# A change to a kernel

A Trainium2 kernel in raw Bass. Each change is traced through the code before it is run; then its result is given, and at the end why.

## The inputs

From the reference program:

~~~python
D_MODEL = 1024
BATCH = 1
SEQ = 512
DEPTH = 1
HEAD_DIM = 64
N_HEADS_MOBA = 8
N_HEADS_SWA = 8
N_KV_SWA = 2
N_HEADS = N_HEADS_MOBA + N_HEADS_SWA
MIX_WIDTH = N_HEADS * HEAD_DIM
W_MOBA = N_HEADS_MOBA * HEAD_DIM
W_SWA = N_HEADS_SWA * HEAD_DIM
W_SWA_KV = N_KV_SWA * HEAD_DIM
IN_COLS = 3 * W_MOBA + W_SWA + 2 * W_SWA_KV
IN_SPLITS = [W_MOBA, 2 * W_MOBA, 3 * W_MOBA, 3 * W_MOBA + W_SWA, 3 * W_MOBA + W_SWA + W_SWA_KV]
MOBA_BLOCK = 256
MOBA_TOPK = 3
MOBA_Q_CHUNK = 64
SWA_WINDOW = 128
SWA_BLOCK = 128
NUM_BUCKETS = 32
MAX_DISTANCE = 128
D_FF = 2816
RMS_EPS = 1e-6
FFN_RES_WEIGHT = 0.5
NEG = -1e30
kernel_name = "hymba_moba_swa_macaron_layer"
_drawn_inputs = setup_inputs
def setup_inputs(seed: int = 0) -> dict:
    key = jax.random.key(seed)
    ks = jax.random.split(key, 19)
    f32 = jnp.float32
    def gain(k, n):
        return 1.0 + 0.05 * jax.random.normal(k, (DEPTH, n), f32)
    def dense(k, fan_in, fan_out):
        return jax.random.normal(k, (DEPTH, fan_in, fan_out), f32) * fan_in ** -0.5
    return {
        "x": jax.random.normal(ks[0], (BATCH, SEQ, D_MODEL), f32),
        "ffn1_pre_g": gain(ks[1], D_MODEL),
        "ffn1_w_gate": dense(ks[2], D_MODEL, D_FF),
        "ffn1_w_up": dense(ks[3], D_MODEL, D_FF),
        "ffn1_w_down": dense(ks[4], D_FF, D_MODEL),
        "ffn1_post_g": gain(ks[5], D_MODEL),
        "mix_pre_g": gain(ks[6], D_MODEL),
        "w_in": dense(ks[7], D_MODEL, IN_COLS),
        "rel_bias": 0.5 * jax.random.normal(ks[8], (NUM_BUCKETS, N_HEADS), f32),
        "moba_out_g": gain(ks[9], W_MOBA),
        "swa_sinks": 0.5 * jax.random.normal(ks[10], (DEPTH, N_HEADS_SWA), f32),
        "swa_out_g": gain(ks[11], W_SWA),
        "w_out": dense(ks[12], MIX_WIDTH, D_MODEL),
        "mix_post_g": gain(ks[13], D_MODEL),
        "ffn2_pre_g": gain(ks[14], D_MODEL),
        "ffn2_w_gate": dense(ks[15], D_MODEL, D_FF),
        "ffn2_w_up": dense(ks[16], D_MODEL, D_FF),
        "ffn2_w_down": dense(ks[17], D_FF, D_MODEL),
        "ffn2_post_g": gain(ks[18], D_MODEL),
    }
def setup_inputs(seed=0):
    import zlib
    import numpy as np
    out = dict(_drawn_inputs(seed))
    spreads = {}
    factors = {'swa_sinks': 8.0, 'ffn2_post_g': 3.67}
    for name, (base, spread) in spreads.items():
        noise = np.random.default_rng([zlib.crc32(name.encode()), seed]).standard_normal(out[name].shape)
        drawn = base * np.exp(spread * noise) if base else spread * noise
        out[name] = __import__('jax').numpy.asarray(drawn.astype(out[name].dtype))
    for name, factor in factors.items():
        out[name] = (out[name] * factor).astype(out[name].dtype)
    return out
~~~

## The kernel

This version passes the check below. Parts that the changes do not touch are left out, as marked.

~~~python
import math
from contextlib import ExitStack
import numpy as np
import concourse.bass as bass
from concourse import mybir
ALU = mybir.AluOpType
ACT = mybir.ActivationFunctionType
F32 = mybir.dt.float32
F32R = mybir.dt.float32r
BF16 = mybir.dt.bfloat16
P = 128
D = 1024
T = 512
F = 2816
KD = D // P
NT = T // P
NF = F // P
HD = 64
W_MOBA = 512
W_SWA = 512
BUCKETS = 32
MAX_DISTANCE = 128
WINDOW = 128
EPS = 1e-6
NEG = -1e30
BIG = 3.0e38
SCALE = HD ** -0.5
RING = 4
UP1 = 0
DOWN1 = UP1 + 2 * NF
IN = DOWN1 + NF
OUT = IN + 18
UP2 = OUT + D // P
DOWN2 = UP2 + 2 * NF
PANELS = DOWN2 + NF
LEAD = 2
PAIRS = 4
UNITS = 16
DRAIN = 3
AT_SQUARE, AT_NORMALISE, AT_TURN, AT_SPLIT = (11, 12, 13, 14), (12, 14, 15, 16), (14, 16, 17, 18), (14, 17, 18, 19)
SPLIT_AT = (1, 5, 9, 13)
LAST_SPLIT_AT = (1, 3, 5, 8)
TAB = 640
def bucket_ranges():
    exact = BUCKETS // 2
    def bucket(n):
        if n < exact:
            return n
        large = exact + int(np.float32(np.log(np.float32(n) / np.float32(exact)) / np.float32(math.log(MAX_DISTANCE / exact)))
                            * np.float32(BUCKETS - exact))
        return min(large, BUCKETS - 1)
    of = [bucket(n) for n in range(T)]
    return [(of.index(b), T - of[::-1].index(b)) for b in range(BUCKETS)]
def build(nc, x, ffn1_pre_g, ffn1_w_gate, ffn1_w_up, ffn1_w_down, ffn1_post_g, mix_pre_g, w_in, rel_bias,
          moba_out_g, swa_sinks, swa_out_g, w_out, mix_post_g, ffn2_pre_g, ffn2_w_gate, ffn2_w_up,
          ffn2_w_down, ffn2_post_g, out):
    ctx = ExitStack()
    with ctx:
        def sb(name, shape, dt=F32, scope=ctx):
            return scope.enter_context(nc.sbuf_tensor(name, shape, dt))
        def sem(name):
            return ctx.enter_context(nc.semaphore(name))
        ps = ctx.enter_context(nc.psum_tensor("ps", [P, 8, 512], F32))
        xres = sb("xres", [P, NT, D])
        xT_hi = sb("xT_hi", [P, KD, T], F32R)
        xT_lo = sb("xT_lo", [P, KD, T], F32R)
# ... lines 67 to 73 left out
        xn = sb("xn", [P, 2, D])
        tmp = sb("tmp", [P, D])
        junk = sb("junk", [P, 2, D], BF16)
        ident = sb("ident", [P, P])
        expo = sb("expo", [P, 2])
        ssy = sb("ssy", [P, 12])
        msy = sb("msy", [P, 12])
        rsy = sb("rsy", [P, 12])
        ssx = sb("ssx", [P, 12])
        msx = sb("msx", [P, 12])
# ... lines 84 to 91 left out
        with ExitStack() as only_ffn:
            hT = sb("hT", [P, NF, T], F32, only_ffn)
            hs_hi = sb("hs_hi", [P, RING, T], F32R, only_ffn)
            hs_lo = sb("hs_lo", [P, RING, T], F32R, only_ffn)
        ksT = sb("ksT", [P, T])
        vs = sb("vs", [P, NT, P])
        vT = sb("vT", [P, T])
        qs, qm, km = sb("qs", [P, T]), sb("qm", [P, T]), sb("km", [P, T])
        vm = sb("vm", [P, NT, P])
        bias_s = sb("bias_s", [P, 2, 2 * P])
# ... lines 102 to 111 left out
        PITCH = 24 * TAB
        scratch = nc.dram_tensor("bias_rows", (P * PITCH,), F32, kind="Internal").ap()
# ... lines 114 to 117 left out
        raw_loaded = [sem(f"raw_loaded{s}") for s in range(RING)]
        hi_ready, lo_ready, panel_used = sem("hi_ready"), sem("lo_ready"), sem("panel_used")
        silu_done, h_done = sem("silu_done"), sem("h_done")
        hs_hi_ready, hs_lo_ready = sem("hs_hi_ready"), sem("hs_lo_ready")
        y_done, ssy_done, rsy_done = sem("y_done"), sem("ssy_done"), sem("rsy_done")
        branch_done, x_ready = sem("branch_done"), sem("x_ready")
        ssx_done, rsx_done, xn_ready = sem("ssx_done"), sem("rsx_done"), sem("xn_ready")
        xT_in_psum, xT_hi_ready, xT_lo_ready = sem("xT_in_psum"), sem("xT_hi_ready"), sem("xT_lo_ready")
        const_ready, pool_step, ident_ready = sem("const_ready"), sem("pool_step"), sem("ident_ready")
        ms_done = sem("ms_done")
        rows_ready, rows_stored = sem("rows_ready"), sem("rows_stored")
        nsink_ready = sem("nsink_ready")
        ks_ready, vs_ready, vT_ready, turned_values = sem("ks_ready"), sem("vs_ready"), sem("vT_ready"), sem("turned_values")
        qs_ready, qm_ready, km_ready, vm_ready = sem("qs_ready"), sem("qm_ready"), sem("km_ready"), sem("vm_ready")
        bias_s_loaded, bias_m_loaded, sink_ready = sem("bias_s_loaded"), sem("bias_m_loaded"), sem("sink_ready")
        scores_done, logits_done, exp_done = sem("scores_done"), sem("logits_done"), sem("exp_done")
        pT_in_psum, pT_by_act, pT_by_dve = sem("pT_in_psum"), sem("pT_by_act"), sem("pT_by_dve")
        pv_done, rinv_done, att_done = sem("pv_done"), sem("rinv_done"), sem("att_done")
        ssa_done, rsa_done, an_ready = sem("ssa_done"), sem("rsa_done"), sem("an_ready")
        aT_in_psum, aT_hi_ready, aT_lo_ready = sem("aT_in_psum"), sem("aT_hi_ready"), sem("aT_lo_ready")
        out_stored = sem("out_stored")
        dve_held = sem("dve_held")
        def bank2(tok):
            return ps[:, 2 * tok:2 * tok + 2, :].rearrange("p b n -> p (b n)")
        def att_cols(h):
            return slice(W_MOBA, D) if h < NT else slice(0, W_MOBA)
        def att_bank(h):
            return 1 if h < NT else 6 + h % 2
        def unit(k):
            win, e, qt = k < 8, k // 4 % 2, k % 4
            return win, e, qt, list(range(max(qt - 1, 0), qt + 1)) if win else list(range(qt + 1))
        def lagging(i, k, lag):
            return (i, k - lag) if k >= lag else (i - 1, k - lag + UNITS)
        def has_lagging(k, lag, first):
            return k - lag < UNITS and (k >= lag or not first)
        def wait_loaded(eng, c, i=0):
            n = c // RING + i + 1
            if c % RING == 0 and c >= IN:
                n = n + (c // RING + i - IN // RING if c < UP2 else UP2 // RING - 1 - IN // RING)
            eng.wait_ge(raw_loaded[c % RING], 16 * n)
        def wait_split(eng, c, i=0):
            eng.wait_ge(hi_ready, c + 4 * i + 1)
            eng.wait_ge(lo_ready, c + 4 * i + 1)
        def stationary_weights(c):
            return [w[:, c % RING, :].rearrange("p (k f) -> p k f", f=P) for w in (w_hi, w_lo)]
        block = ctx.enter_context(nc.Block())
        def hold_here(eng, counter):
            eng.sem_inc(counter, 1)
        @block.sync
        def _(sp):
            def load_x(t):
                sp.dma_start(xres[:, t, :], x[0, t * P:(t + 1) * P, :]).then_inc(x_loaded[t], 16)
            def wait_free(c, i):
                sp.wait_ge(lo_ready, c + 4 * i - RING + 1)
            def column_panel(c, i, w, col, free=True):
                if free:
                    wait_free(c, i)
                sp.dma_start(raw[:, c % RING, :].rearrange("p (k f) -> p k f", f=P),
                             w[0, :, bass.ds(col, P)].rearrange("(k p) f -> p k f", p=P)) \
                    .then_inc(raw_loaded[c % RING], 16)
            def row_panel(c, i, w, row):
                wait_free(c, i)
                parts = 2 if c % RING == 0 and IN <= c < UP2 else 1
                for n in range(parts):
                    cols = slice(n * (D // parts), (n + 1) * (D // parts))
                    sp.dma_start(raw[:, c % RING, cols], w[0, bass.ds(row, P), cols]).then_inc(raw_loaded[c % RING], 16)
            def up_panels(base, w_gate, w_up):
                if base == 0:
                    for j in range(RING):
                        load_x(j)
                        if j % 2 == 0:
                            continue
                        for p in (j - 1, j):
                            column_panel(p, 0, (w_gate, w_up)[p % 2], p // 2 * P, free=False)
                with sp.Fori(1 if base == 0 else 0, NF // 2) as i:
                    for j in range(RING):
                        column_panel(base + j, i, (w_gate, w_up)[j % 2], (2 * i + j // 2) * P)
            def down_panels(base, w):
                for d in range(2):
                    row_panel(base + d, 0, w, d * P)
                with sp.Fori(0, (NF - 2) // RING) as i:
                    for j in range(RING):
                        row_panel(base + 2 + j, i, w, (2 + 4 * i + j) * P)
# ... lines 201 to 219 left out
            for t in range(NT):
                sp.wait_ge(x_ready, 9 + t)
                sp.dma_start(out[0, t * P:(t + 1) * P, :], xres[:, t, :]).then_inc(out_stored, 16)
            sp.wait_ge(out_stored, 16 * NT)
        @block.gpsimd
        def _(pool):
            def gain(dst, src, done, c0=0, n=D):
                pool.dma_start(dst[:, c0:c0 + n], src.to_broadcast([P, n])).then_inc(done, 16)
# ... lines 228 to 234 left out
            def inverse_rms(ss, ms, rs, done, scale):
                eps = EPS * (4 if scale == 4.0 / D else 1)
                nc.gpsimd.tensor_scalar(ms, ss, scale, eps, ALU.mult, ALU.add).then_inc(ms_done, 1)
                n_ms[0] += 1
                pool.wait_ge(ms_done, n_ms[0])
                nc.gpsimd.tensor_tensor(rs, ms, expo[:, 0:ms.shape[1]], ALU.pow).then_inc(done, 1)
            def pre(n):
                pool.wait_ge(ssx_done, n + 1)
                inverse_rms(ssx[:, n:n + 1], msx[:, n:n + 1], rsx[:, n:n + 1], rsx_done, 1.0 / D)
            def of_att(h):
                pool.wait_ge(ssa_done, h + 1)
                inverse_rms(ssa[:, h:h + 1], msa[:, h:h + 1], rsa[:, h:h + 1], rsa_done, 1.0 / W_MOBA)
            def post(m, scale):
                pool.wait_ge(ssy_done, m + 1)
                inverse_rms(ssy[:, m:m + 1], msy[:, m:m + 1], rsy[:, m:m + 1], rsy_done, scale)
            for t in range(NT):
# ... lines 251 to 259 left out
            pool.wait_ge(small_loaded, 48)
            nc.gpsimd.tensor_scalar(nsink[:, :], sinks[:, :], -1.0, None, ALU.mult).then_inc(nsink_ready, 1)
            for b, (first, end) in enumerate(bucket_ranges()):
                nc.gpsimd.tensor_copy(rows[:, :, T - end:T - first],
# ... lines 264 to 274 left out
            for t in range(NT):
                post(t, 4.0 / D)
                pre(4 + t)
            pool.wait_ge(branch_done, 4)
            gain(g_b, mix_post_g, gain_b)
            pool.wait_ge(xn_ready, 8)
# ... lines 281 to 298 left out
            def two_rows(offset, pitch, n):
                return skewed[:, bass.ds(offset, 2 * pitch)].rearrange("q (e r) -> q e r", e=2)[:, :, 0:n]
# ... lines 301 to 311 left out
        def _(pe):
            def three_passes(dst, a, b, start, stop):
                nc.tensor.matmul(dst, a[0], b[0], start=start, stop=False)
                nc.tensor.matmul(dst, a[0], b[1], start=False, stop=False)
                return nc.tensor.matmul(dst, a[1], b[0], start=False, stop=stop)
            def columns_product(c, bank, ks=range(KD), tokens=slice(0, T)):
                w = stationary_weights(c)
                for k in ks:
                    last = three_passes(ps[:, bank, tokens], [v[:, k, :] for v in w],
                                        [xT_hi[:, k, tokens], xT_lo[:, k, tokens]], k == 0, k == KD - 1)
                return last
            def first_panels(c, banks, n):
                for half in range(2):
                    pe.wait_ge(xT_hi_ready, 2 * (n + 2 * half + 2))
                    pe.wait_ge(xT_lo_ready, 2 * (n + 2 * half + 2))
                    for j in range(RING):
                        if half == 0:
                            wait_split(pe, c + j)
                        last = columns_product(c + j, banks[j], tokens=slice(T // 2 * half, T // 2 * (half + 1)))
                        if half == 1:
                            last.then_inc(panel_used, 1)
                        elif j in (0, 2):
                            transposes(n + 2 + j // 2)
            def up_tile(base, i, t):
                before = 0 if base == UP1 else NF
                pe.wait_ge(h_done, before + 2 * i + t - 1)
                for side in range(2):
                    wait_split(pe, base + 2 * t + side, i)
                    columns_product(base + 2 * t + side, 2 * side + t).then_inc(panel_used, 1)
            def up(base, n):
                first_panels(base, (0, 2, 1, 3), n)
                with pe.Fori(1, NF // 2) as i:
                    for t in range(2):
                        up_tile(base, i, t)
            def row_products(c, act_hi, act_lo, tok, start, stop, halves=(0, 1)):
                lhs = [act_hi[:, tok * P:(tok + 1) * P], act_lo[:, tok * P:(tok + 1) * P]]
                for half in halves:
                    cols = slice(512 * half, 512 * half + 512)
                    last = three_passes(ps[:, 2 * tok + half, :], lhs,
                                        [w_hi[:, c % RING, cols], w_lo[:, c % RING, cols]], start, stop)
                return last
            def down_panel(base, d, i=0, start=False):
                c = base + d
                wait_split(pe, c, i)
                n = (0 if base == DOWN1 else NF) + d + 4 * i + 1
                pe.wait_ge(hs_hi_ready, n)
                pe.wait_ge(hs_lo_ready, n)
                for tok in (2, 3, 0, 1):
                    if start and tok == 0:
                        pe.wait_ge(h_done, NF if base == DOWN1 else 2 * NF)
                    last = row_products(c, hs_hi[:, d % RING, :], hs_lo[:, d % RING, :], tok, start, False)
                last.then_inc(panel_used, 1)
            def transposes(n):
                tok = n % NT
                pe.wait_ge(xn_ready, n + 1)
                for k in range(KD):
                    last = nc.tensor.transpose(ps[:, 2 * tok + k // 4, k % 4 * P:(k % 4 + 1) * P],
                                               xn[:, n % 2, k * P:(k + 1) * P], ident[:, :])
                last.then_inc(xT_in_psum, 1)
            def last_rows(c0, acts, chain, staged=None):
                for tok in range(NT):
                    for j in range(RING):
# ... lines 374 to 380 left out
                        if tok == NT - 1:
                            last.then_inc(panel_used, 1)
                        elif j == RING - 1:
                            last.then_inc(y_done, 1)
                        if chain is not None and tok >= 2 and j == 1:
                            transposes(chain + tok - 2)
            def down(base, chain):
                for d in range(2):
                    down_panel(base, d, start=d == 0)
                with pe.Fori(0, (NF - 2) // RING - 1) as i:
                    for j in range(RING):
                        down_panel(base, 2 + j, i)
                d0 = NF - RING
                last_rows(base + d0, lambda j: (hs_hi[:, (d0 + j) % RING, :], hs_lo[:, (d0 + j) % RING, :]), chain,
                          (0 if base == DOWN1 else NF) + d0)
# ... lines 396 to 400 left out
            def values_to_tokens():
                for tok in range(NT):
                    last = nc.tensor.transpose(ps[:, 1, tok * P:(tok + 1) * P], vT[:, tok * P:(tok + 1) * P], ident[:, :])
                last.then_inc(turned_values, 1)
            def project(i, k, following):
# ... lines 406 to 411 left out
                if k == 0:
                    wait_split(pe, IN + 4, i)
                if k == 4:
                    pe.wait_ge(qm_ready, i + 1)
                    wait_split(pe, IN + 5, i)
                if k == 8:
                    pe.wait_ge(km_ready, i + 1)
                    wait_split(pe, IN + 6, i)
                if k == 12:
                    pe.wait_ge(vm_ready, i + 1)
                    wait_split(pe, IN + 7, i)
                last = columns_product(IN + 4 + j, j % 2, [2 * (k % 4), 2 * (k % 4) + 1])
                if k % 4 == 3:
                    last.then_inc(panel_used, 1)
            def scores(i, k):
                win, e, qt, kts = unit(k)
                g = UNITS * i + k
                if k == 0:
                    pe.wait_ge(qs_ready, i + 1)
                if k == 1 and isinstance(i, int) and i == 0:
                    pe.wait_ge(qm_ready, 1)
                if k == 8:
# ... lines 434 to 438 left out
                elif g >= 2:
                    pe.wait_ge(logits_done, g - 1)
                q, kk = (qs, ksT) if win else (qm, km)
                rows_ = slice(HD * e, HD * e + HD)
                nc.tensor.matmul(ps[:, 2 + k % 2, 0:len(kts) * P], q[rows_, qt * P:(qt + 1) * P],
                                 kk[rows_, kts[0] * P:(kts[-1] + 1) * P], start=True, stop=True).then_inc(scores_done, 1)
            def turn(i, k, first):
                win, e, qt, kts = unit(k)
                g = UNITS * i + k
                pe.wait_ge(exp_done, g + 1)
                if k >= 2 or not first:
                    pe.wait_ge(pT_by_act if k % 2 == 0 else pT_by_dve, 8 * i + k // 2)
                for n in range(len(kts)):
                    last = nc.tensor.transpose(ps[:, 4 + k % 2, n * P:(n + 1) * P], prob[:, k % RING, n * P:(n + 1) * P],
                                               ident[:, :])
                last.then_inc(pT_in_psum, 1)
            def values(i, k, first):
                win, e, qt, kts = unit(k)
                pe.wait_ge(pT_by_act if k % 2 == 0 else pT_by_dve, 8 * i + k // 2 + 1)
                if qt == 0 and (k >= 8 or not first):
                    pe.wait_ge(att_done, 4 * i + k // 4 - 1)
                if k == 8:
                    pe.wait_ge(vm_ready, i + 1)
                v = vs if win else vm
                for n, kt in enumerate(kts):
                    last = nc.tensor.matmul(ps[:, 6 + k // 4 % 2, qt * HD:(qt + 1) * HD], pT[:, k % 2, n * P:(n + 1) * P],
                                            v[:, kt, HD * e:HD * e + HD], start=n == 0, stop=n == len(kts) - 1)
                last.then_inc(pv_done, 1)
            first_panels(IN, (0, 1, 2, 3), 4)
            pe.wait_ge(vT_ready, 1)
            values_to_tokens()
            pe.wait_ge(ks_ready, 1)
            pe.wait_ge(vs_ready, 1)
            def att_transposes(h):
                pe.wait_ge(an_ready, h + 1)
                if h == 0:
                    pe.wait_ge(vm_ready, PAIRS)
                elif h < NT:
                    pe.wait_ge(aT_lo_ready, h)
                elif h < NT + 2:
                    pe.wait_ge(att_done, 4 * PAIRS)
                else:
                    pe.wait_ge(aT_lo_ready, h - 1)
                for n in range(4):
                    last = nc.tensor.transpose(ps[:, att_bank(h), n * P:(n + 1) * P],
                                               xn[:, h % 4 // 2, (h % 2 * 4 + n) * P:(h % 2 * 4 + n + 1) * P], ident[:, :])
                last.then_inc(aT_in_psum, 1)
            def window_rows(d, tok, halves=(0, 1)):
                k = W_MOBA // P + d
                return row_products(OUT + d, xT_hi[:, k, :], xT_lo[:, k, :], tok, d == 0, False, halves)
            def window_output(k):
                if k in AT_TURN:
                    att_transposes(AT_TURN.index(k))
                if 15 <= k < 15 + RING:
                    d = k - 15
                    if k == 15:
                        pe.wait_ge(km_ready, PAIRS)
                        pe.wait_ge(aT_hi_ready, 1)
                        pe.wait_ge(aT_lo_ready, 1)
                    wait_split(pe, OUT + d)
                    window_rows(d, 0, (0,))
            def attention(i, first, following):
                for k in range(UNITS if following else UNITS + DRAIN):
                    if k < UNITS:
                        scores(i, k)
                    if has_lagging(k, 2, first):
                        turn(*lagging(i, k, 2), first)
                    if has_lagging(k, 3, first):
                        values(*lagging(i, k, 3), first)
                    if k < UNITS:
                        project(i, k, following)
                    if not following:
                        window_output(k)
# ... lines 512 to 518 left out
            for d in range(RING):
                for tok in (1, 2):
                    if d == 0 and tok == 1:
                        pe.wait_ge(logits_done, PAIRS * UNITS)
                    elif d == 0:
# ... lines 524 to 529 left out
            for d in range(RING):
                if d == 0:
                    pe.wait_ge(aT_lo_ready, 2 * NT)
                window_rows(d, 3).then_inc(panel_used, 1)
            last_rows(OUT + RING, lambda j: (xT_hi[:, j, :], xT_lo[:, j, :]), 8)
            up(UP2, 8)
            down(DOWN2, None)
        @block.scalar
        def _(act):
            def split_hi(c, i=0, first=False):
                wait_loaded(act, c, i)
                if not first:
                    act.wait_ge(panel_used, c + 4 * i - RING + 1)
                nc.scalar.activation(w_hi[:, c % RING, :], raw[:, c % RING, :], ACT.Copy).then_inc(hi_ready, 1)
            squares = []
            def square_sum(src, dst, done, count):
                if len(squares) >= 2:
                    act.wait_ge(*squares[-2])
                nc.scalar.activation(junk[:, len(squares) % 2, 0:src.shape[1]], src, ACT.Square, accum_out=dst) \
                    .then_inc(done, 1)
                squares.append((done, count))
            def sum_y(m):
                if m % NT < NT - 1:
                    act.wait_ge(y_done, (NT - 1) * (m // NT) + m % NT + 1)
                else:
                    act.wait_ge(panel_used, (DOWN1 + NF, OUT + D // P, DOWN2 + NF)[m // NT])
                square_sum(bank2(m % NT), ssy[:, m:m + 1], ssy_done, m + 1)
            def sum_x(n, y=None):
                if y is not None:
                    act.wait_ge(x_ready, y + 1)
                square_sum(xres[:, n % NT, :], ssx[:, n:n + 1], ssx_done, n + 1)
            def turned_hi(n):
                tok = n % NT
                act.wait_ge(xT_in_psum, n + 1)
                for b in range(2):
                    nc.scalar.activation(xT_hi[:, 4 * b:4 * b + 4, tok * P:(tok + 1) * P],
                                         ps[:, 2 * tok + b, :].rearrange("p (k t) -> p k t", t=P), ACT.Copy) \
                        .then_inc(xT_hi_ready, 1)
            def silu(base, i, t):
                n = (0 if base == UP1 else NF) + 2 * i + t
                act.wait_ge(panel_used, base + 4 * i + 2 * t + 1)
                if not isinstance(i, int) or base == UP2:
                    act.wait_ge(h_done, n - 1)
                nc.scalar.activation(tmp[:, 512 * t:512 * t + 512], ps[:, t, :], ACT.Silu).then_inc(silu_done, 1)
            def up(base, down_base):
                for t in range(2):
                    split_hi(base + RING + t)
                    silu(base, 0, t)
                for d in range(2):
                    stage_hidden(down_base, d)
                with act.Fori(1, NF // 2) as i:
                    for t in range(2):
                        for side in range(2):
                            split_hi(base + 2 * t + side + LEAD, i)
                        silu(base, i, t)
            def stage_hidden(base, d, i=0):
                if d >= RING or not isinstance(i, int):
                    act.wait_ge(panel_used, base + d + 4 * i - RING + 1)
                act.wait_ge(h_done, (0 if base == DOWN1 else NF) + d + 4 * i + 1)
                nc.scalar.activation(hs_hi[:, d % RING, :], hT[:, bass.ds(d + 4 * i, 1), :].rearrange("p a t -> p (a t)"),
                                     ACT.Copy).then_inc(hs_hi_ready, 1)
            def down(base, chain):
                for d in range(2):
                    split_hi(base + d + LEAD)
                    stage_hidden(base, d + LEAD)
                with act.Fori(0, (NF - 2) // RING - 1) as i:
                    for j in range(RING):
                        split_hi(base + 2 + j + LEAD, i)
                        stage_hidden(base, 2 + j + LEAD, i)
                for d in range(NF - RING, NF - LEAD):
                    split_hi(base + d + LEAD)
                    stage_hidden(base, d + LEAD)
            def norms(m, n, following):
                for t in range(2):
                    sum_y(m + t)
                    sum_x(n + t, m + t)
                turned_hi(n)
                sum_y(m + 2)
                split_hi(following)
                turned_hi(n + 1)
                split_hi(following + 1)
                sum_x(n + 2, m + 2)
                sum_y(m + 3)
                split_hi(following + 2)
                turned_hi(n + 2)
                sum_x(n + 3, m + 3)
                split_hi(following + 3)
                turned_hi(n + 3)
            for t in range(0, NT, 2):
                for u in (t, t + 1):
                    act.wait_ge(x_loaded[u], 16)
                    sum_x(u)
                if t == 2:
                    split_hi(2, first=True)
                    split_hi(3, first=True)
                    turned_hi(2)
                    turned_hi(3)
                else:
# ... lines 628 to 630 left out
                    split_hi(1, first=True)
            up(UP1, DOWN1)
            down(DOWN1, 4)
            norms(0, 4, IN)
            def evacuate(dst, wait, count, ready, bank, scale=1.0):
                act.wait_ge(wait, count)
                nc.scalar.activation(dst, ps[:, bank, :], ACT.Copy, scale=scale).then_inc(ready, 1)
            def project(i, k, following):
                at = SPLIT_AT if following else LAST_SPLIT_AT
                if k in at:
                    split_hi(IN + 4 + LEAD + at.index(k), i)
                if k == 4:
                    evacuate(km[:, :], panel_used, IN + 4 * i + 5, km_ready, 0)
                if k == 10:
                    evacuate(vm[:, :, :].rearrange("p t c -> p (t c)"), turned_values, i + 2, vm_ready, 1)
                if k == 12 and following:
                    evacuate(qs[:, :], panel_used, IN + 4 * i + 7, qs_ready, 0, SCALE)
            def exponent(i, k, first):
                win, e, qt, kts = unit(k)
                g = UNITS * i + k
                act.wait_ge(logits_done, g + 1)
                if k >= RING or not first:
                    act.wait_ge(pT_in_psum, g - RING + 1)
                if k % 4 == 0 and not first:
                    act.wait_ge(att_done, 4 * i + k // 4 - 3)
                if k == 0:
                    act.wait_ge(sink_ready, 3 * (i + 1))
                n = len(kts) * P
                src = s_win[:, e, k % 2, 2 * P - n:2 * P + 1] if win else s_moba[:, k % 2, 0:n]
                nc.scalar.activation(prob[:, k % RING, 0:n + win], src, ACT.Exp, scale=-1.0, bias=nmax[:, k:k + 1],
                                     accum_out=psumrow[:, k:k + 1]).then_inc(exp_done, 1)
            def evacuate_turned(i, k, first):
                if k % 2:
                    return
                n = len(unit(k)[3]) * P
                act.wait_ge(pT_in_psum, UNITS * i + k + 1)
                if k >= 2 or not first:
                    act.wait_ge(pv_done, UNITS * i + k - 1)
                nc.scalar.activation(pT[:, 0, 0:n], ps[:, 4, 0:n], ACT.Copy).then_inc(pT_by_act, 1)
            evacuate(ksT[:, :], panel_used, IN + 1, ks_ready, 0)
            split_hi(IN + 4)
            split_hi(IN + 5)
            evacuate(vs[:, :, :].rearrange("p t c -> p (t c)"), turned_values, 1, vs_ready, 1)
            evacuate(qs[:, :], panel_used, IN + 3, qs_ready, 2, SCALE)
            def sum_att(h):
                square_sum(att[:, h % NT, att_cols(h)], ssa[:, h:h + 1], ssa_done, h + 1)
            def att_hi(h):
                tok, k0 = h % NT, att_cols(h).start // P
                act.wait_ge(aT_in_psum, h + 1)
                nc.scalar.activation(xT_hi[:, k0:k0 + 4, tok * P:(tok + 1) * P],
                                     ps[:, att_bank(h), :].rearrange("p (k t) -> p k t", t=P), ACT.Copy) \
                    .then_inc(aT_hi_ready, 1)
            def window_output(k):
                if k in AT_SQUARE:
                    if k == AT_SQUARE[0]:
                        act.wait_ge(att_done, 4 * PAIRS - 2)
                    sum_att(AT_SQUARE.index(k))
                if k in AT_SPLIT:
                    att_hi(AT_SPLIT.index(k))
            def attention(i, first, following):
                for k in range(UNITS if following else UNITS + DRAIN):
                    if k < UNITS:
                        exponent(i, k, first)
                    if has_lagging(k, 2, first):
                        evacuate_turned(*lagging(i, k, 2), first)
                    if k < UNITS:
                        project(i, k, following)
                    if not following:
                        window_output(k)
            attention(0, True, True)
            with act.Fori(1, PAIRS - 1) as i:
                attention(i, False, True)
            attention(PAIRS - 1, False, False)
            att_hi(NT - 1)
            act.wait_ge(att_done, 4 * PAIRS)
            for t in range(NT):
                sum_att(NT + t)
            for t in range(NT):
                att_hi(NT + t)
            for d in range(RING):
                split_hi(OUT + RING + d)
            norms(4, 8, UP2)
            up(UP2, DOWN2)
            down(DOWN2, None)
            for t in range(NT):
                sum_y(8 + t)
        @block.vector
        def _(dve):
            def split_lo(c, i=0):
                dve.wait_ge(hi_ready, c + 4 * i + 1)
                nc.vector.tensor_tensor(w_lo[:, c % RING, :], raw[:, c % RING, :], w_hi[:, c % RING, :].bitcast(F32),
                                        ALU.subtract).then_inc(lo_ready, 1)
            def branch(m, g):
                dve.wait_ge(rsy_done, m + 1)
                if m % NT:
                    dve.wait_ge(x_ready, m)
                nc.vector.scalar_tensor_tensor(out=tmp[:, :], in0=bank2(m % NT), scalar=rsy[:, m:m + 1], in1=g[:, :],
                                               op0=ALU.mult, op1=ALU.mult).then_inc(branch_done, 1)
            def residual(m):
                dve.wait_ge(branch_done, m + 1)
                nc.vector.tensor_tensor(xres[:, m % NT, :], xres[:, m % NT, :], tmp[:, :], ALU.add).then_inc(x_ready, 1)
            def normalise(n, g):
                dve.wait_ge(rsx_done, n + 1)
                if n >= 2:
                    dve.wait_ge(xT_in_psum, n - 1)
                nc.vector.scalar_tensor_tensor(out=xn[:, n % 2, :], in0=xres[:, n % NT, :], scalar=rsx[:, n:n + 1],
                                               in1=g[:, :], op0=ALU.mult, op1=ALU.mult).then_inc(xn_ready, 1)
            def turned_lo(n):
                tok = n % NT
                for b in range(2):
                    dve.wait_ge(xT_hi_ready, 2 * n + b + 1)
                    span = (slice(None), slice(4 * b, 4 * b + 4), slice(tok * P, (tok + 1) * P))
                    nc.vector.tensor_tensor(xT_lo[span], ps[:, 2 * tok + b, :].rearrange("p (k t) -> p k t", t=P),
                                            xT_hi[span].bitcast(F32), ALU.subtract).then_inc(xT_lo_ready, 1)
            def hidden(base, i, t):
                n = (0 if base == UP1 else NF) + 2 * i + t
                dve.wait_ge(silu_done, n + 1)
                dve.wait_ge(panel_used, base + 4 * i + 2 * t + 2)
                nc.vector.tensor_tensor(hT[:, bass.ds(2 * i + t, 1), :].rearrange("p a t -> p (a t)"),
                                        ps[:, 2 + t, :], tmp[:, 512 * t:512 * t + 512], ALU.mult).then_inc(h_done, 1)
            def up(base, down_base):
                for t in range(2):
                    split_lo(base + RING + t)
                    hidden(base, 0, t)
                for d in range(2):
                    stage_hidden(down_base, d)
                with dve.Fori(1, NF // 2) as i:
                    for t in range(2):
                        for side in range(2):
                            split_lo(base + 2 * t + side + LEAD, i)
                        hidden(base, i, t)
            def stage_hidden(base, d, i=0):
                dve.wait_ge(hs_hi_ready, (0 if base == DOWN1 else NF) + d + 4 * i + 1)
                nc.vector.tensor_tensor(hs_lo[:, d % RING, :], hT[:, bass.ds(d + 4 * i, 1), :].rearrange("p a t -> p (a t)"),
                                        hs_hi[:, d % RING, :].bitcast(F32), ALU.subtract).then_inc(hs_lo_ready, 1)
            def down(base):
                for d in range(2):
                    split_lo(base + d + LEAD)
                    stage_hidden(base, d + LEAD)
                with dve.Fori(0, (NF - 2) // RING - 1) as i:
                    for j in range(RING):
                        split_lo(base + 2 + j + LEAD, i)
                        stage_hidden(base, 2 + j + LEAD, i)
                for d in range(NF - RING, NF - LEAD):
                    split_lo(base + d + LEAD)
                    stage_hidden(base, d + LEAD)
            def norms(m, n, g_post, g_pre, following):
                for t in range(2):
                    branch(m + t, g_post)
                    residual(m + t)
                    normalise(n + t, g_pre)
                turned_lo(n)
                branch(m + 2, g_post)
                split_lo(following)
                residual(m + 2)
                turned_lo(n + 1)
                split_lo(following + 1)
                normalise(n + 2, g_pre)
                branch(m + 3, g_post)
                residual(m + 3)
                split_lo(following + 2)
                turned_lo(n + 2)
                normalise(n + 3, g_pre)
                split_lo(following + 3)
                turned_lo(n + 3)
            dve.wait_ge(gain_a, 16)
            for t in range(0, NT, 2):
                normalise(t, g_a)
                normalise(t + 1, g_a)
                if t == 2:
                    split_lo(2)
                    split_lo(3)
                    turned_lo(2)
                    turned_lo(3)
                else:
                    split_lo(0)
                    turned_lo(0)
                    turned_lo(1)
                    split_lo(1)
            up(UP1, DOWN1)
            down(DOWN1)
            dve.wait_ge(gain_b, 16)
            dve.wait_ge(gain_c, 16)
            norms(0, 4, g_b, g_c, IN)
            def evacuate(dst, count, ready, bank, scale=1.0):
                dve.wait_ge(panel_used, count)
                nc.vector.tensor_scalar(dst, ps[:, bank, :], scale, None, ALU.mult).then_inc(ready, 1)
            def project(i, k, following):
                at = SPLIT_AT if following else LAST_SPLIT_AT
                if k in at:
                    split_lo(IN + 4 + LEAD + at.index(k), i)
                if k == 8:
                    evacuate(vT[:, :], IN + 4 * i + 6, vT_ready, 1)
            def queries(i):
                evacuate(qm[:, :], IN + 4 * i + 4, qm_ready, 1, SCALE)
            def logits(i, k, first):
                win, e, qt, kts = unit(k)
# ... lines 828 to 837 left out
                if not isinstance(i, int):
                    hold_here(dve, dve_held)
                nc.vector.tensor_tensor_reduce(
                    out=s_win[:, e, k % 2, 2 * P - n:2 * P] if win else s_moba[:, k % 2, 0:n],
                    in0=ps[:, 2 + k % 2, 0:n], in1=bias_s[:, e, 2 * P - n:2 * P] if win else bias_m[:, e, T - n:T],
                    scale=-1.0, scalar=nsink_now[:, e:e + 1] if win else BIG, op0=ALU.add, op1=ALU.min,
                    accum_out=nmax[:, k:k + 1]).then_inc(logits_done, 1)
            def evacuate_turned(i, k, first):
                if k % 2 == 0:
                    return
                n = len(unit(k)[3]) * P
                dve.wait_ge(pT_in_psum, UNITS * i + k + 1)
                if k >= 2 or not first:
                    dve.wait_ge(pv_done, UNITS * i + k - 1)
                nc.vector.tensor_copy(pT[:, 1, 0:n], ps[:, 5, 0:n]).then_inc(pT_by_dve, 1)
            def head_done(i, h):
                g = 4 * i + h
                win, e = h < 2, h % 2
                dve.wait_ge(pv_done, 4 * (g + 1))
                dve.wait_ge(exp_done, 4 * (g + 1))
                nc.vector.reciprocal(rinv[:, 4 * h:4 * h + 4], psumrow[:, 4 * h:4 * h + 4]).then_inc(rinv_done, 1)
                dve.wait_ge(rinv_done, g + 1)
                col = W_MOBA + (i + 4 * e) * HD if win else (2 * i + e) * HD
                nc.vector.tensor_tensor(att[:, :, bass.ds(col, HD)],
                                        ps[:, 6 + e, 0:4 * HD].rearrange("p (t c) -> p t c", c=HD),
                                        rinv[:, 4 * h:4 * h + 4].rearrange("p (t a) -> p t a", a=1)
                                        .to_broadcast([P, NT, HD]), ALU.mult).then_inc(att_done, 1)
            evacuate(vT[:, :], IN + 2, vT_ready, 1)
            evacuate(qm[:, :], IN + 4, qm_ready, 3, SCALE)
            split_lo(IN + 4)
            split_lo(IN + 5)
            def normalise_att(h):
                dve.wait_ge(rsa_done, h + 1)
                if h >= NT:
                    dve.wait_ge(aT_in_psum, h - NT + 1)
                cols = att_cols(h)
                nc.vector.scalar_tensor_tensor(out=xn[:, h % 4 // 2, h % 2 * 512:(h % 2 + 1) * 512],
                                               in0=att[:, h % NT, cols], scalar=rsa[:, h:h + 1], in1=g_a[:, cols],
                                               op0=ALU.mult, op1=ALU.mult).then_inc(an_ready, 1)
            def att_lo(h):
                tok, k0 = h % NT, att_cols(h).start // P
                dve.wait_ge(aT_hi_ready, h + 1)
                span = (slice(None), slice(k0, k0 + 4), slice(tok * P, (tok + 1) * P))
                nc.vector.tensor_tensor(xT_lo[span], ps[:, att_bank(h), :].rearrange("p (k t) -> p k t", t=P),
                                        xT_hi[span].bitcast(F32), ALU.subtract).then_inc(aT_lo_ready, 1)
            def window_output(k):
                if k in AT_NORMALISE:
                    if k == AT_NORMALISE[0]:
                        dve.wait_ge(gain_a, 48)
                    normalise_att(AT_NORMALISE.index(k))
                if k in AT_SPLIT:
                    att_lo(AT_SPLIT.index(k))
            def attention(i, first, following):
                for k in range(UNITS if following else UNITS + DRAIN):
# ... lines 892 to 895 left out
                    if k in (7, 10, 15):
                        head_done(i, (k - 6) // 4)
                    if k == 3 and not first:
                        head_done(i - 1, 3)
                    if k == 1 and not first:
                        queries(i)
                    if k < UNITS:
# ... lines 903 to 917 left out
            for d in range(RING):
                split_lo(OUT + RING + d)
            dve.wait_ge(gain_b, 32)
            dve.wait_ge(gain_c, 32)
            norms(4, 8, g_b, g_c, UP2)
            up(UP2, DOWN2)
            down(DOWN2)
            dve.wait_ge(gain_d, 16)
            for t in range(NT):
                branch(8 + t, g_d)
                residual(8 + t)
_INS = ['x', 'ffn1_pre_g', 'ffn1_w_gate', 'ffn1_w_up', 'ffn1_w_down', 'ffn1_post_g', 'mix_pre_g', 'w_in', 'rel_bias',
        'moba_out_g', 'swa_sinks', 'swa_out_g', 'w_out', 'mix_post_g', 'ffn2_pre_g', 'ffn2_w_gate', 'ffn2_w_up',
        'ffn2_w_down', 'ffn2_post_g']
_OUTS = [((1, T, D), 'float32')]
def kernel(**inputs):
# ... lines 934 to 939 left out
    for name in _INS:
        a = _np.ascontiguousarray(inputs[name])
        arrays[f"in_{name}_dram"] = a
        args.append(nc.dram_tensor(f"in_{name}_dram", a.shape, _mybir.dt.from_np(a.dtype), kind="ExternalInput").ap())
    for i, (shape, dtype) in enumerate(_OUTS):
        dt = _mybir.dt.from_np(_np.dtype(dtype))
        args.append(nc.dram_tensor(f"out_{i}_dram", shape, dt, kind="ExternalOutput").ap())
# ... lines 947 to 951 left out
~~~

## The check

Each version is built for the chip and then run in the instruction-level simulator with its race detector on. The run must end, and the outputs must be finite and agree with the reference within bounds. A version can fail by a data race, a semaphore race, a deadlock, NaN or inf, wrong values, a read of memory that it has not written, or a refusal by the build. The simulator fills memory that was never written with NaN and refuses most reads of bytes that still belong to an earlier tile.

## Change 1, to the kernel above

~~~diff
--- before.py
+++ after.py
@@ -39,7 +39,7 @@
 DRAIN = 3
 AT_SQUARE, AT_NORMALISE, AT_TURN, AT_SPLIT = (11, 12, 13, 14), (12, 14, 15, 16), (14, 16, 17, 18), (14, 17, 18, 19)
 SPLIT_AT = (1, 5, 9, 13)
-LAST_SPLIT_AT = (1, 3, 5, 8)
+LAST_SPLIT_AT = (1, 3, 5, 15)
 TAB = 640
 def bucket_ranges():
     exact = BUCKETS // 2
@@ -137,6 +137,11 @@
         aT_in_psum, aT_hi_ready, aT_lo_ready = sem("aT_in_psum"), sem("aT_hi_ready"), sem("aT_lo_ready")
         out_stored = sem("out_stored")
         dve_held = sem("dve_held")
+        def wait_y(eng, m):
+            if m % NT < NT - 1:
+                eng.wait_ge(y_done, (NT - 1) * (m // NT) + m % NT + 1)
+            else:
+                eng.wait_ge(panel_used, (DOWN1 + NF, OUT + D // P, DOWN2 + NF)[m // NT])
         def bank2(tok):
             return ps[:, 2 * tok:2 * tok + 2, :].rearrange("p b n -> p (b n)")
         def att_cols(h):
@@ -549,10 +554,7 @@
                     .then_inc(done, 1)
                 squares.append((done, count))
             def sum_y(m):
-                if m % NT < NT - 1:
-                    act.wait_ge(y_done, (NT - 1) * (m // NT) + m % NT + 1)
-                else:
-                    act.wait_ge(panel_used, (DOWN1 + NF, OUT + D // P, DOWN2 + NF)[m // NT])
+                wait_y(act, m)
                 square_sum(bank2(m % NT), ssy[:, m:m + 1], ssy_done, m + 1)
             def sum_x(n, y=None):
                 if y is not None:
@@ -600,15 +602,16 @@
                     split_hi(base + d + LEAD)
                     stage_hidden(base, d + LEAD)
             def norms(m, n, following):
-                for t in range(2):
-                    sum_y(m + t)
-                    sum_x(n + t, m + t)
+                sum_y(m)
+                sum_x(n, m)
+                sum_y(m + 1)
                 turned_hi(n)
+                sum_x(n + 1, m + 1)
                 sum_y(m + 2)
                 split_hi(following)
                 turned_hi(n + 1)
+                sum_x(n + 2, m + 2)
                 split_hi(following + 1)
-                sum_x(n + 2, m + 2)
                 sum_y(m + 3)
                 split_hi(following + 2)
                 turned_hi(n + 2)
@@ -721,14 +724,15 @@
                 nc.vector.tensor_tensor(w_lo[:, c % RING, :], raw[:, c % RING, :], w_hi[:, c % RING, :].bitcast(F32),
                                         ALU.subtract).then_inc(lo_ready, 1)
             def branch(m, g):
-                dve.wait_ge(rsy_done, m + 1)
+                wait_y(dve, m)
                 if m % NT:
                     dve.wait_ge(x_ready, m)
-                nc.vector.scalar_tensor_tensor(out=tmp[:, :], in0=bank2(m % NT), scalar=rsy[:, m:m + 1], in1=g[:, :],
-                                               op0=ALU.mult, op1=ALU.mult).then_inc(branch_done, 1)
+                nc.vector.tensor_tensor(tmp[:, :], bank2(m % NT), g[:, :], ALU.mult).then_inc(branch_done, 1)
             def residual(m):
                 dve.wait_ge(branch_done, m + 1)
-                nc.vector.tensor_tensor(xres[:, m % NT, :], xres[:, m % NT, :], tmp[:, :], ALU.add).then_inc(x_ready, 1)
+                dve.wait_ge(rsy_done, m + 1)
+                nc.vector.scalar_tensor_tensor(out=xres[:, m % NT, :], in0=tmp[:, :], scalar=rsy[:, m:m + 1],
+                                               in1=xres[:, m % NT, :], op0=ALU.mult, op1=ALU.add).then_inc(x_ready, 1)
             def normalise(n, g):
                 dve.wait_ge(rsx_done, n + 1)
                 if n >= 2:
@@ -775,14 +779,16 @@
                     split_lo(base + d + LEAD)
                     stage_hidden(base, d + LEAD)
             def norms(m, n, g_post, g_pre, following):
-                for t in range(2):
-                    branch(m + t, g_post)
-                    residual(m + t)
-                    normalise(n + t, g_pre)
+                branch(m, g_post)
+                residual(m)
+                normalise(n, g_pre)
+                branch(m + 1, g_post)
+                residual(m + 1)
                 turned_lo(n)
+                normalise(n + 1, g_pre)
                 branch(m + 2, g_post)
+                residual(m + 2)
                 split_lo(following)
-                residual(m + 2)
                 turned_lo(n + 1)
                 split_lo(following + 1)
                 normalise(n + 2, g_pre)
~~~

### Trace

1. The diff, hunk by hunk.
   - `LAST_SPLIT_AT`: the fourth split moves from k=8 to k=15 (ACT `split_hi`, DVE `split_lo`; `hi_ready`, `lo_ready`).
   - `wait_y`: the wait on `y_done`/`panel_used` becomes a helper.
   - `sum_y` calls it on ACT.
   - ACT `norms`: `sum_x(n+1)` moves behind `turned_hi(n)`; `sum_x(n+2)` moves ahead of `split_hi(following+1)`.
   - `branch`: waits `wait_y` in place of `rsy_done`, multiplies `bank2(m % NT)` by g into `tmp`.
   - `residual`: waits `rsy_done`, computes tmp*rsy + xres.
   - DVE `norms`: `turned_lo(n)` comes ahead of `normalise(n+1)`; `residual(m+2)` ahead of `split_lo(following)`.

2. Can the late split deadlock? NF=22, so IN=66 and OUT=84. For i=3 the panel is IN+6+3+12 = 87 = OUT+3. `split_hi` waits `panel_used >= 87-4+1 = 84`, i.e. all IN panels used. The last pair has only panels 82 and 83 left, so 84 is reachable; the exact PE lines in `project` are left out. On PE, `wait_split(OUT+d)` begins at k=15 with d=0 (panel 84, split at k=1), and d=3 is met at k=18. ACT reaches its k=15 split after `exponent(15)`, which needs `scores(15)`, issued by PE before its own `window_output(15)`. DVE then needs only `hi_ready >= 88`. k=15 is below UNITS=16, so the call happens. Splits stay in ascending panel order. No cycle appears in the printed lines.

3. Is `wait_y` the same wait for ACT? m=0: `y_done >= 1`; m=5: 3+1+1 = 5; m=3: `panel_used >= DOWN1+NF = 66`; m=11: DOWN2+NF. These equal the removed expressions. The semaphores only count up, all their increments come from PE matmuls, which complete in order, and several engines may wait on them, so no semaphore race arises.

4. Do the reordered `norms` deadlock? With m=0, n=4:
   - ACT: `sum_y(0)`, `sum_x(4)` after `x_ready >= 1`, `sum_y(1)`, `turned_hi(4)` after `xT_in_psum >= 5`, then `sum_x(5)`.
   - DVE: `branch(0)`, `residual(0)`, `normalise(4)`, `branch(1)`, `residual(1)`, `turned_lo(4)`, `normalise(5)`.
   - PE: `transposes(4)` at tok=2, j=1 needs `xn_ready >= 5`, which `normalise(4)` gives. `transposes(5)` at tok=3, j=1 needs `xn_ready >= 6`.
   - Pool: `post(0)`, `pre(4)`, `post(1)`, `pre(5)`; `rsy_done` 2 needs only `sum_y(1)`, which precedes `turned_hi(4)`.
   
   Then `split_hi(66)` waits `panel_used >= 63`, incremented at tok=3, j=0, before `transposes(5)`; `sum_x(6)` waits `x_ready >= 3` from `residual(2)`, now ahead of `split_lo`. `normalise(6)` waits `xT_in_psum >= 5`, met. Every wait has an earlier producer, so the order drains.

5. Are `junk` and `tmp` safe? `square_sum` waits for the square two back through the `squares` list, built in the new order, so the counts follow. `branch(1)` waits `x_ready >= 1`, hence `residual(0)` has finished reading `tmp`. `branch(0)` skips that wait; the earlier `tmp` users are `silu` and `hidden`, and PE waited `h_done >= NF` before the rows that end in `y_done`. `branch(4)` follows `y_done >= 4`, far behind `residual(3)` through `xn_ready`. Both hold.

6. Are the new operands legal and the arithmetic the same? `tensor_tensor` takes one PSUM input and SBUF g, within the limit of one PSUM tensor input. `scalar_tensor_tensor` takes three SBUF operands starting at partition 0. (y*g)*rs + x is the old value up to rounding. The gain tile's reload waits `branch_done >= 4`, after its last read, and `rsy` is read after `rsy_done`.

7. What did the removed `rsy_done` wait order? Formerly the chain ran: ACT Square reads `bank2(m % NT)`, `ssy_done`, Pool power, `rsy_done`, DVE `branch` reads `bank2(m % NT)`. ACT and DVE thus never read those banks together. Now, for m=0, both engines wait for `y_done >= 1` and both then read banks 0 and 1:
   - ACT: `square_sum(bank2(m % NT), ...)`, 1024 columns on 128 partitions.
   - DVE: `tensor_tensor(tmp[:, :], bank2(m % NT), g[:, :], ...)`, the same 1024 columns.
   
   Does some other wait keep them apart? `branch(0)` has only `wait_y`; its `x_ready` wait is skipped. `sum_y(0)` has `wait_y` and a wait on older squares. Neither waits on the other's completion. m=1 adds `x_ready >= 1` on DVE, while ACT has just waited `x_ready >= 1` for `sum_x(4)`; still nothing orders the two reads of banks 2 and 3.

8. Does read against read matter? The Trainium skill's PSUM page says that two of the three engines may not access the same bank in the same partition at once, that ScalarE read with VectorE read raises `PSUM_COLLISION`, and that the colliding readers mostly get wrong data. The bytes being unmodified does not save the pair. All four quadrants are shared, and both streams begin on the same increment, so overlap is the expected schedule.

9. Do the repeats and neighbouring accesses alter this? m=4..7 and the tail `sum_y(8+t)`/`branch(8+t)` have the same pair. For m=3 both wait `panel_used >= 66`, banks 6 and 7. Elsewhere the printed ACT and DVE reads are kept apart: `silu` reads bank t and `hidden` bank 2+t; `turned_lo` follows `xT_hi_ready` for its bank. PE overwriting is safe: `transposes(4)` into banks 0, 1 waits `xn_ready >= 5`, behind `branch(0)`, and behind `sum_y(0)` through `rsy_done` in `residual(0)`.

10. Weighing: the split move, the queue orders, `tmp`, `junk`, gains and operands all close. The one open place is the pair in step 7, met first at m=0 on banks 0 and 1: ACT and DVE on one PSUM bank with no semaphore between. A detector that asks only for a write would let two reads through, which leaves a real chance of a pass; the check, however, counts a PSUM bank conflict as a race. The forecast is a data race by bank conflict.

Verdict before the run: it fails with a data race (chance of passing: 36 in 100).

### Result

The version failed with a data race.

~~~text
PsumBankConflict: PSUM bank conflict (core 0): Activation READ(ps) and the earlier DVE READ(ps) both use PSUM bank 0, partitions 0-31, and nothing orders them: the earlier instruction is DVE instruction #123 and engine Activation is only synchronized with DVE instructions through #122.
Prior Instruction I-4353 : DVE TensorTensor wait:S[y_done]>=1 out=[dt.float32@tmp_set:[[1024, 128], [1, 1024]]] in=[dt.float32@ps_set:[[4096, 128], [1, 1024]], dt.float32@g_b_set:[[1024, 128], [1, 1024]]] op=AluOpType.mult  update:S[branch_done]++1
Current Instruction I-3458 : ACT Activation wait:S[ssx_done]>=3 out=[dt.bfloat16@junk_set:[[2048, 128], [1, 1024]], dt.float32@ssy_set:[[12, 128], [1, 1]]] in=[dt.float32@ps_set:[[4096, 128], [1, 1024]], 0, 1, 0] func=ActivationFunctionType.Square  update:S[ssy_done]++1
~~~

## Trying a fix

Steps 7 and 8 found this fault. The DVE TensorTensor, instruction #123, waits only for y_done>=1, while the Activation is synchronized with DVE through #122. Both read bank 0. DVE must wait for ssy_done, which covers every m; rsy_done may stay in residual, preserving the overlap with Pool.

~~~diff
--- before.py
+++ after.py
@@ -725,5 +725,5 @@
                                         ALU.subtract).then_inc(lo_ready, 1)
             def branch(m, g):
-                wait_y(dve, m)
+                dve.wait_ge(ssy_done, m + 1)
                 if m % NT:
                     dve.wait_ge(x_ready, m)
~~~

The Square signals ssy_done on completion, so every branch reads its banks afterwards and inherits the order behind PE. The wait is weaker than the original rsy_done wait, and all its increments come from ACT. Each sum_y(m) precedes anything on ACT that needs residual(m), so no cycle appears. PE still overwrites the banks only behind xn_ready. The remaining risk is a fault in the late split or reordered norms, whose neighbouring lines are partly left out. Chance of passing: 88 in 100.

The patched version passed the check.

The run confirms that `ssy_done` orders the two reads and that no further fault shows in the simulator; the patched version was not run on a chip. The patch cures the fault. It gives up the overlap of Square with the `branch` product, but keeps that product independent of Pool's power. The late split and the `norms` orders passed together with it; none was tested alone. The printed code shows no other place to mend.

## Why change 1 failed

The deciding rule is in the message and on the Trainium skill's PSUM page: accesses of two engines to one bank and quadrant need an order, reads against reads included. Before the change, Pool raised `rsy_done` only after `ssy_done`, so the Square had ended when `branch` read. That page measured ScalarE read with VectorE read raising `PSUM_COLLISION` with mostly wrong data, so the outputs on a chip would be at risk when the streams overlap; this kernel was not run on a chip.

The trace in hindsight. Step 7 decided it, and step 8 supplied the read-against-read rule. Recounted: panel 87, `panel_used >= 84`, `split_hi(66)` at 63, and `y_done` 1, 4 and 5 agree with the code.

The doubt in step 10, that a detector "asks only for a write", is settled: the message reports READ against READ. Step 2 rested partly on the left-out lines of `project`. The failing run stopped at m=0, so the later pairs of step 9 were never reported in a run. The patched version keeps every hunk of the change but the one wait, and its pass bears out steps 2, 4 and 6 in the simulator, the late split, the `norms` orders and the new operands taken together.

To carry over. When a wait is moved to an earlier semaphore so that an instruction that uses PSUM may start sooner, check whether the removed wait also kept it from another engine's access to the same PSUM bank and quadrant; two reads need an order there too.
